# A change to a kernel

A Trainium2 kernel in raw Bass. Each change is traced through the code before it is run; then its result is given, and at the end why.

## The inputs

From the reference program:

~~~python
D_MODEL = 2048
BATCH = 1
SEQ = 512
DEPTH = 2
CHUNK = 64
N_MEM = 256
N_EVEN = (DEPTH + 1) // 2
N_ODD = DEPTH // 2
EPS = 1e-6
A_HEADS = 8
A_HEAD_DIM = 128
A_WIDTH = A_HEADS * A_HEAD_DIM
A_CONV = 4
B_HEADS = 8
B_QK_DIM = 64
B_QK_WIDTH = B_HEADS * 2 * B_QK_DIM
B_V_DIM = 2 * B_QK_DIM
B_WIDTH = B_HEADS * B_V_DIM
Q_BLOCK = 128
ROPE_THETA = 10000.0
C_WIDTH = D_MODEL
C_CONV = 3
M_HEADS = 4
M_HEAD_DIM = 128
M_WIDTH = M_HEADS * M_HEAD_DIM
AB_SIZES = (3 * A_WIDTH, A_WIDTH, A_HEADS, A_HEADS, B_QK_WIDTH, B_QK_WIDTH, B_WIDTH, B_WIDTH)
AB_IN = 4 * A_WIDTH + 2 * A_HEADS + 2 * B_QK_WIDTH + 2 * B_WIDTH
AB_OUT = A_WIDTH + B_WIDTH
kernel_name = 'hybrid_gdn_diffattn_shortconv_trunk'
_drawn_inputs = setup_inputs
def setup_inputs(seed: int = 0) -> dict:
    key = jax.random.key(seed)
    ks = jax.random.split(key, 22)
    f32 = jnp.float32
    def normal(k, shape, scale):
        return jax.random.normal(k, shape, f32) * scale
    def gain(k, shape):
        return 1.0 + normal(k, shape, 0.05)
    dt = jnp.exp(jax.random.uniform(ks[10], (N_EVEN, A_HEADS), f32, math.log(1e-3), math.log(1e-1)))
    return {
        'x': normal(ks[0], (BATCH, SEQ, D_MODEL), 1.0),
        'mem': normal(ks[1], (BATCH, N_MEM, D_MODEL), 1.0),
        'norm_pre': gain(ks[2], (DEPTH, D_MODEL)),
        'norm_post': gain(ks[3], (DEPTH, D_MODEL)),
        'xattn_norm_pre': gain(ks[4], (DEPTH, D_MODEL)),
        'xattn_norm_post': gain(ks[5], (DEPTH, D_MODEL)),
        'mem_norm': gain(ks[6], (DEPTH, D_MODEL)),
        'ab_w_in': normal(ks[7], (N_EVEN, D_MODEL, AB_IN), D_MODEL ** -0.5),
        'a_conv': normal(ks[8], (N_EVEN, A_CONV, 3 * A_WIDTH), A_CONV ** -0.5),
        'a_A_log': jnp.log(jax.random.uniform(ks[9], (N_EVEN, A_HEADS), f32, 1.0, 16.0)),
        'a_dt_bias': jnp.log(jnp.expm1(dt)),
        'a_out_norm': gain(ks[11], (N_EVEN, A_HEAD_DIM)),
        'b_lambda': normal(ks[12], (N_EVEN, 4, B_QK_DIM), 0.1),
        'b_out_norm': gain(ks[13], (N_EVEN, B_V_DIM)),
        'ab_w_out': normal(ks[14], (N_EVEN, AB_OUT, D_MODEL), AB_OUT ** -0.5),
        'c_w_in': normal(ks[15], (N_ODD, D_MODEL, 4 * C_WIDTH), D_MODEL ** -0.5),
        'c_conv': normal(ks[16], (N_ODD, C_CONV, C_WIDTH), C_CONV ** -0.5),
        'c_w_out': normal(ks[17], (N_ODD, C_WIDTH, D_MODEL), C_WIDTH ** -0.5),
        'm_w_q': normal(ks[18], (DEPTH, D_MODEL, 2 * M_WIDTH), D_MODEL ** -0.5),
        'm_w_kv': normal(ks[19], (DEPTH, D_MODEL, 2 * M_WIDTH), D_MODEL ** -0.5),
        'm_w_o': normal(ks[20], (DEPTH, M_WIDTH, D_MODEL), M_WIDTH ** -0.5),
    }
def setup_inputs(seed=0):
    import zlib
    import numpy as np
    out = dict(_drawn_inputs(seed))
    spreads = {}
    factors = {}
    for name, (base, spread) in spreads.items():
        noise = np.random.default_rng([zlib.crc32(name.encode()), seed]).standard_normal(out[name].shape)
        drawn = base * np.exp(spread * noise) if base else spread * noise
        out[name] = jnp.asarray(drawn.astype(out[name].dtype))
    for name, factor in factors.items():
        out[name] = (out[name] * factor).astype(out[name].dtype)
    return out
~~~

## The kernel

This version passes the check below. Parts that the changes do not touch are left out, as marked.

~~~python
import concourse.bass as bass
import concourse.mybir as mybir
import math
from contextlib import ExitStack
import numpy as np
F32, F32R = mybir.dt.float32, mybir.dt.float32r
ALU, ACT, AX = mybir.AluOpType, mybir.ActivationFunctionType, mybir.AxisListType
P = 128
T, D, MEM = 512, 2048, 256
KT = D // P
TT = T // P
EPS = 1e-6
# ... lines 13 to 27 left out
C_Q0, P_Q0 = C_OUT0 + 8, P_OUT0 + 2
C_O0, P_O0 = C_Q0 + 16, P_Q0 + 4
C_C, P_C = C_O0 + 8, P_O0 + 8
C_OUT1, P_OUT1 = C_C + 16, P_C + 4
C_Q1, P_Q1 = C_OUT1 + 8, P_OUT1 + 2
C_O1, P_O1 = C_Q1 + 16, P_Q1 + 4
# ... lines 34 to 50 left out
class Steps:
    def __init__(self, sem, book):
        self.sem, self.book, self.n, self.i = sem, book, 0, 0
    def round(self, i):
        self.n, self.i = 0, i
    def did(self, name=None):
        self.n += 1
        if name is not None:
            self.book[name] = self.n
        self.book["/"] = max(self.book.get("/", 0), self.n)
        return self.sem, 1
    def __call__(self, name, i=0):
        return self.sem, i * self.book.get("/", 0) + self.book.get(name, 1)
    def last(self):
        return self.sem, self.i * self.book.get("/", 0) + self.n
# ... lines 66 to 96 left out
def split_ahead(split, tiles_, k, c0):
    if k in tiles_:
        split(c0 + tiles_.index(k) + 3)
# ... lines 100 to 114 left out
S_FIRST = (0, 6, 34, 40)
# ... lines 116 to 118 left out
HT = T // 2
# ... lines 120 to 127 left out
def evacs(q, name):
    return 12 * q + ("p1", "v5a", "v5", "C11", "C22a", "C22", "base_a", "base", "C12a", "C12", "C21a", "C21").index(name) + 1
def hops_at(names, slots, lo, hi):
    return [n for n, s in zip(names, slots) if lo <= s < hi]
def build(nc, books, dram):
    ctx = ExitStack()
    with ctx:
        sb = lambda name, width, dt=F32: ctx.enter_context(nc.sbuf_tensor(name, [P, width], dt))
        sem = lambda name: ctx.enter_context(nc.semaphore(name))
        steps = lambda name: Steps(sem(name), books.setdefault(name, {}))
# ... lines 138 to 149 left out
        t_v5 = sb("fifth", HT)
# ... lines 151 to 230 left out
        corner_of = lambda j, f, h: dst(j)[:, f * T + h * HT:f * T + (h + 1) * HT]
        p1, v5, base = const[:, P:P + HT], t_v5[:, :], kept_base
        v7 = const[:, P + HT:P + HT + T]
# ... lines 234 to 244 left out
        four = lambda t, k, h: t.rearrange("p (k n) -> p k n", n=T)[:, k:k + 4, h * HT:(h + 1) * HT]
        fourths = lambda b: Y[:, 10 * T + 4 * b * HT:10 * T + 4 * (b + 1) * HT].rearrange("p (k n) -> p k n", n=HT)
        turned_o = nc.alloc_sbuf_tensor_at("turned_third_out", [P, KT * T // 2], F32R, offset=work_at + 4 * (KT + 1) * T)
        third_out = work[:, (KT + 1) * T:(KT + 9) * T]
        own_fourths = lambda b: Y[:, (4 + 2 * b) * T:(6 + 2 * b) * T].rearrange("p (k n) -> p k n", n=HT)
        fourths_out = lambda r, b: own_fourths(b) if r == 0 else own_fourths(0) if b else four(Y, 8, 0)
        sq_out = lambda r, k: ((square_home[:, :], rs[:, :])[k % 2] if r == 0 else
                               Y[:, (14 + k % 2) * T:(15 + k % 2) * T] if r == 2 and k < 12 else
                               sqt[:, (k % 2) * T:(k % 2 + 1) * T])
        out_corner = lambda n, f, h: Y[:, (2 * n + f) * T + h * HT:(2 * n + f) * T + (h + 1) * HT]
# ... lines 255 to 257 left out
        def moving(q, pos, kt):
# ... lines 259 to 262 left out
            else:
                k, h = ((kt, 0), (kt + 8, 0), (kt + 8, 1), (kt, 1))[(0, 3, 5, 6).index(pos)]
                both = H_both.rearrange("p (a k n) -> p a k n", a=2, n=T)[:, :, k, h * HT:(h + 1) * HT]
# ... lines 266 to 268 left out
        high_half, low_half = (lambda t: t[:, 0:HT]), (lambda t: t[:, HT:T])
        bank = lambda pair, n, width=T: acc[2 * (pair % 2) + n][:, 0:width]
        head2 = lambda t: t.rearrange("p (h n) -> p h n", h=2)
        tiles = lambda t: t.rearrange("p (t n) -> p t n", n=P)
        over_tiles = lambda t, n: t.unsqueeze(1).broadcast_to([P, n, P])
        over_row = lambda t, n, w: t.unsqueeze(2).broadcast_to([P, n, w])
        psum_tiles = lambda m: m[:, :, :].rearrange("p b (t n) -> p (b t) n", n=P)
        flat = lambda m: m[:, :, :].rearrange("p b n -> p (b n)")
        halves = lambda t: t.rearrange("p (t a n) -> p t a n", a=2, n=CH)
        wq_q = wq.rearrange("p (t n) -> p t n", n=4 * CH)[:, :, CH:3 * CH]
        wq_w = wq.rearrange("p (t a n) -> p t a n", a=4, n=CH)[:, :, 0:4:3, :]
        xt = lambda k: X[:, bass.ds(k * T, T)]
        yt = lambda k: Y[:, bass.ds(k * T, T)]
        mem_k = lambda k: mem_in_sb[:, k * MEM:(k + 1) * MEM]
        mem_h = lambda H, l, k: H[:, l * KT * MEM + k * MEM:l * KT * MEM + (k + 1) * MEM]
        mkt = lambda l, h: mk[:, (l * MH + h) * MEM:(l * MH + h + 1) * MEM]
        params_in, consts_in, tables_in, gate_in, reloaded, reloaded2, out_done = (
            sem(n) for n in ("params_in", "consts_in", "tables_in", "gate_in", "reloaded", "reloaded2", "out_done"))
        gain_in = sem("gain_in")
        x_in, mem_in = [sem(f"x_in{k}") for k in range(KT)], [sem(f"mem_in{g}") for g in range(4)]
        raw_in = [sem(f"raw_in{n}") for n in range(RAW_SLOTS)]
        hi_ready, lo_ready, chunk_used = sem("hi_ready"), sem("lo_ready"), sem("chunk_used")
        acc_free = sem("acc_free")
        blocks_out, blocks_in, inverse_out, inverse_in = (sem(n) for n in ("blocks_out", "blocks_in", "inverse_out", "inverse_in"))
        const_set = sem("const_set")
        decay_out, decay_in = sem("decay_out"), sem("decay_in")
        s_in = {(r, n): sem(f"wino_{r}_{n}_in") for r in ("r0", "r1", "r2") for n in range(2)}
        a22_in, s3_in = sem("wino_a22_in"), sem("wino_s3_in")
        s_sum = {name: sem(f"wino_{name}_summed") for name in ("S1", "S2", "S3", "S4")}
        s_hi, s_lo, s_used = (sem(f"wino_{n}") for n in ("hi", "lo", "used"))
        s_p1, s_p7, s_c11, s_ev = (sem(f"wino_{n}") for n in ("p1", "p7", "c11", "evacuated"))
        turn_scaled, turn_in, turn_hi, turn_lo = (sem(f"turned_{n}") for n in ("scaled", "sums", "hi", "lo"))
        x_kept, y_kept, x_back, x_back2 = (sem(n) for n in ("x_kept", "y_kept", "x_back", "x_back2"))
        early_set, early_done = sem("early_set"), sem("early_done")
        y_back = [sem(f"y_back{k}") for k in range(KEPT_Y)]
        SM, SA, SV, SG = steps("start_mm"), steps("start_act"), steps("start_vec"), steps("start_pool")
        EA, EV = steps("evac_act"), steps("evac_vec")
        GM, GA, GV, GG = steps("delta_mm"), steps("delta_act"), steps("delta_vec"), steps("delta_pool")
        BM, BA, BV, BG = steps("attn_mm"), steps("attn_act"), steps("attn_vec"), steps("attn_pool")
        MM, MA, MV, MG = steps("mem_mm"), steps("mem_act"), steps("mem_vec"), steps("mem_pool")
        OA, OG = steps("outproj_act"), steps("outproj_pool")
        ZA, ZV = steps("split_act"), steps("split_vec")
        NM, NA, NV, NG = steps("norm_mm"), steps("norm_act"), steps("norm_vec"), steps("norm_pool")
        CM, CA, CV = steps("cross_mm"), steps("cross_act"), steps("cross_vec")
        VA, VV = steps("conv_act"), steps("conv_vec")
        TA, TV = steps("z_act"), steps("z_vec")
        WA, WV = steps("wino_act"), steps("wino_vec")
        YA, YV = steps("last_in_act"), steps("last_in_vec")
        FM, FA, FV, FG = steps("final_mm"), steps("final_act"), steps("final_vec"), steps("final_pool")
        block = ctx.enter_context(nc.Block())
        LAYERS_Q, LAYERS_O, P_Q, P_O = (C_Q0, C_Q1), (C_O0, C_O1), (P_Q0, P_Q1), (P_O0, P_O1)
        @block.sync
        def _(sp):
            sp.dma_start(par[:, :], dram["parameters"]).then_inc(params_in, 16)
            def load(w, block, g, n=0):
                if isinstance(n, int):
                    g, n = g + 16 * n, 0
                if g >= RAW_SLOTS:
                    sp.wait_ge(lo_ready, 16 * n + g - RAW_SLOTS + 1)
                c = g % RAW_SLOTS
                sp.dma_start(raw[:, c * CW:(c + 1) * CW], w[bass.ds(P * block, P), :]).then_inc(raw_in[c], 16)
            def load_pair(w, block, g, n=0):
                for c in range(4):
                    load(w, block + c, g + c, n)
            def ab_loads(like, n=0):
                block = 4 * ((16 + like - 4 if like >= 4 else like) + n)
                for j, sec in enumerate((3072, 0, 1024, 2048)):
# ... lines 336 to 463 left out
            for c in (0, 2):
                after_pairs(S_FIRST[1], c)
                j, kt0 = opening_chunk(c)
                load(dram["m_w_q"], 4 * j + kt0 // 4, C_Q0 + c)
# ... lines 468 to 470 left out
            load(dram["m_w_q"], 4 * opening_chunk(1)[0] + opening_chunk(1)[1] // 4, C_Q0 + 1)
            residual_back(0, 1)
            after_pairs(S_FIRST[1], 3)
            load(dram["m_w_q"], 4 * opening_chunk(3)[0] + opening_chunk(3)[1] // 4, C_Q0 + 3)
# ... lines 475 to 501 left out
            for c in (0, 2, 1, 3):
                j, kt0 = opening_chunk(c)
                after_pairs(S_FIRST[3], c)
                load(dram["m_w_q"], 16 + 4 * j + kt0 // 4, C_Q1 + c)
# ... lines 506 to 521 left out
        def _(act):
            is_split = set()
            def split(g, n=0):
                if isinstance(n, int):
                    g, n = g + 16 * n, 0
                    if g >= CHUNKS or g in is_split:
                        return
                    is_split.add(g)
                c, s = g % RAW_SLOTS, g % SPLIT_SLOTS
                act.wait_ge(raw_in[c], 16 * (g // RAW_SLOTS + 1) + 16 * (16 // RAW_SLOTS) * n)
                if g >= SPLIT_SLOTS:
                    act.wait_ge(chunk_used, 16 * n + g - SPLIT_SLOTS + 1)
                act.activation(w_hi[:, s * CW:(s + 1) * CW], raw[:, c * CW:(c + 1) * CW], ACT.Copy)\
                    .then_inc(hi_ready, 1)
# ... lines 536 to 545 left out
            def start_square(k):
                act.activation(sq_in[:, k * T:(k + 1) * T], xt(k), ACT.Square).then_inc(*SA.did(f"sq{k}"))
# ... lines 548 to 555 left out
            act.wait_ge(early_done, 1)
# ... lines 557 to 571 left out
            def delta(name, i):
                if name == "begin":
                    GA.round(i)
                    act.wait_ge(*EV("s11", i))
                    for a in range(2):
                        act.activation(halves(sq)[:, :, 1 - a, :], halves(qc)[:, :, a, :], ACT.Square)\
# ... lines 578 to 580 left out
                elif name == "tr":
                    act.wait_ge(*GM("tr", i))
                    act.wait_ge(decay_out, 16)
                    for h in range(2):
                        for t in range(TT):
                            n, o = h * TT + t, slice(h * T + t * P, h * T + (t + 1) * P)
                            act.activation(c_t[:, o], M[h][:, t * P:(t + 1) * P], ACT.Square,
# ... lines 588 to 614 left out
                elif name[0] == "s":
# ... lines 616 to 621 left out
                    if c % 2:
                        act.wait_ge(*GA.last())
                        for h in range(2):
                            n, o = h * TT + t, slice(h * T + t * P, h * T + (t + 1) * P)
                            act.activation(c_t[:, o], o_tok[:, o], ACT.Square, accum_out=stat[:, n:n + 1])\
# ... lines 627 to 630 left out
            def attn(name, i):
# ... lines 632 to 658 left out
                elif name in ("b03", "b13"):
                    act.wait_ge(*BM(name, i))
                    for t in range(TT):
                        o = slice(t * P, (t + 1) * P)
                        act.activation(o_sq[:, o], M[3][:, o], ACT.Square, accum_out=stat[:, t:t + 1])\
# ... lines 664 to 678 left out
            def mem_squares(g):
# ... lines 680 to 682 left out
                act.activation(tanh_t, mem_in_sb[:, 4 * g * MEM:4 * (g + 1) * MEM], ACT.Square)\
# ... lines 684 to 790 left out
            def out_square(r, n, pair):
                for j in range(2):
                    final = (n, j) == (7, 1)
                    act.wait_ge(*((chunk_used, done_at(pair)) if final else (acc_free, 2 * pair + j + 1)))
                    if n:
                        act.wait_ge(*OG(f"a{2 * n + j - 2}", r))
                    act.activation(sqt[:, j * T:(j + 1) * T], bank(pair, j) if final else yt(2 * n + j), ACT.Square)\
                        .then_inc(*OA.did(f"s{2 * n + j}"))
            def out_phase(r, c0, p0, per):
                OA.round(r)
# ... lines 801 to 808 left out
            def norm(r):
# ... lines 810 to 812 left out
                for k in range(KT):
# ... lines 814 to 817 left out
                    act.activation(yt(k), xt(k), ACT.Square).then_inc(*NA.did(f"sq{k}"))
                    split_ahead(split, ACT_AHEAD, k, (C_Q0, C_C, C_Q1)[r])
# ... lines 820 to 869 left out
            def product_copy(i, ready):
                q, pos = divmod(i, 7)
                if pos == 1:
                    act.wait_ge(s_used, i)
                    if q:
                        act.wait_ge(s_ev, evacs(q - 1, "C21"))
                    act.activation(p1, high_half(s_bank(q, 0)), ACT.Copy).then_inc(s_p1, 1)
                elif pos == 2:
                    act.wait_ge(s_used, i)
                    if q:
                        act.wait_ge(s_ev, evacs(q - 1, "base"))
                    act.activation(v7, s_bank(q, 1), ACT.Copy).then_inc(s_p7, 1)
                elif pos == 4:
                    act.wait_ge(s_used, i)
                    for sem_, at_ in ready:
                        act.wait_ge(sem_, at_)
                    act.activation(corner(q, 0, 0), high_half(s_bank(q, 3)), ACT.Copy).then_inc(s_c11, 1)
            def turned_high_out(r, b, n):
                if n == 0:
                    act.wait_ge(turn_in, 8 * r + 4 * b + 2)
                    to, of = four(turned_x, 4 * b, 0), before_first(b)
                elif n == 1:
                    act.wait_ge(turn_in, 8 * r + 4 * b + (3 if r else 4))
                    to, of = four(turned_x, 4 * b + 8, 0), before_second(b)
                elif n == 2:
                    act.wait_ge(turn_in, 8 * r + 4 * b + 1)
                    to, of = four(turned_o, 4 * b, 0), four(third_out, 4 * b, 1)
                else:
                    act.wait_ge(turn_in, 8 * r + 8)
                    act.wait_ge(chunk_used, S_BASE[r] + 16)
                    to, of = four(H_hi, 4 * b, 1), fourths_out(r, b)
                act.activation(to, of, ACT.Copy, scale=-1.0 if n == 1 else 1.0).then_inc(turn_hi, 1)
            def out_squares(r, k, ready):
                act.wait_ge(*ready)
# ... lines 904 to 909 stand in the diff
                OA.round(r)
                for c in (2, 3, 4):
                    split(c0 + c)
                for n in (2, 0, 1):
                    turned_high_out(r, 0, n)
                split(c0 + 5)
                split(c0 + 6)
                for n in (2, 0, 1):
                    turned_high_out(r, 1, n)
                act.wait_ge(turn_in, 8 * r + 8)
                for k in (0, 1):
                    out_squares(r, k, (acc_free, 2 * p0 + k + 1))
                split(c0 + 7)
                for i in range(first, first + S_SLOTS):
                    s_split(i)
                for i in range(first, end):
                    q, pos = divmod(i, 7)
                    n = q - S_FIRST[r] + 2
                    product_copy(i, [(turn_lo, 8 * r + 8)] + ([OG("a11", r)] if n == 7 else []))
                    if i > first and i + 2 < end:
                        s_split(i + 2)
                    if n == 2 and pos in (1, 2):
                        turned_high_out(r, pos - 1, 3)
                    if pos in (2, 3):
                        k = 2 * n - 4 + pos
                        if n == 7 and pos == 2:
                            act.wait_ge(s_used, end - 7 + 2)
                        out_squares(r, k, (acc_free, 2 * (p0 + 2)) if n == 2 else (s_ev, evacs(q - 1, "C21")))
                    if i >= end - 2:
# ... lines 939 to 945 stand in the diff
            wino_out(0)
            norm(0)
            cross(0)
            out_phase(1, C_O0, P_O0, 1)
            norm(1)
            def turned_high(b, n):
                if n == 0:
                    act.wait_ge(turn_in, 8 + 4 * b + 2)
                    to, of = four(turned_x, 4 * b, 0), before_first(b)
                elif n == 1:
                    act.wait_ge(turn_in, 8 + 4 * b + 4)
                    to, of = four(turned_x, 4 * b + 8, 0), before_second(b)
                elif n == 2:
                    act.wait_ge(turn_in, 8 + 4 * b + 1)
                    to, of = four(turned_y, 4 * b, 0), before_third(b)
                else:
                    act.wait_ge(turn_in, 16)
                    act.wait_ge(chunk_used, C_C + 16)
                    to, of = four(H_hi, 4 * b, 1), fourths(b)
                act.activation(to, of, ACT.Copy, scale=-1.0 if n == 1 else 1.0).then_inc(turn_hi, 1)
            def scaled(kt):
                act.wait_ge(x_kept, 16 * KT)
                act.wait_ge(*NV("lo15", 1))
                for k in (kt, kt + 8):
                    act.activation(xt(k), xt(k), ACT.Copy, scale=pcol("norm_pre", KT + k)).then_inc(turn_scaled, 1)
            def z_tanh(n):
                act.wait_ge(*WV("zr", n))
                act.activation(y_at(n), bb, ACT.Tanh, scale=0.5).then_inc(*WA.did("t"))
            def conv_first():
                for c in range(16):
# ... lines 976 to 992 left out
            def wino_group(n):
                r = n - 1
                WA.round(r)
                for s in range(28):
                    i, j = CONV_I + 28 * r + s, s // 7
                    if j == 3:
                        ready = [WV("cb", r)]
                    elif j == 2:
                        ready = [WV("y", r)]
                    else:
                        ready = [WV("cu" if j == 0 else "conv", r - 1) if r else (acc_free, 2 * (P_C + 4))]
                    product_copy(i, ready)
# ... lines 1005 to 1041 left out
            def last_projection():
                for u, (f, t) in enumerate(LAST_UNITS):
# ... lines 1044 to 1050 left out
                    act.activation(sqt[:, (u % 2) * T:(u % 2 + 1) * T], acc[u % 4][:, :], ACT.Square,
# ... lines 1052 to 1060 left out
        def _(pe):
            pe.wait_ge(early_set, 1)
            for k in range(16):
                early = pe.matmul(M[3], gate_pair[:, 0:P], gate_pair[:, :], start=True, stop=True)
            early.then_inc(early_done, 1)
# ... lines 1066 to 1086 left out
            def chunk(g, pair, kt0, last_kt, width=T, hi=None, lo=None, ready=None, between=None, n=0, first_kt=0):
# ... lines 1088 to 1095 left out
                for k in range(4):
                    kt = kt0 + k
                    if ready is not None:
                        pe.wait_ge(*ready(kt))
# ... lines 1100 to 1109 left out
            def gates(step):
                if step == 0:
                    pe.wait_ge(*SV("gate_lo"))
                    for k in range(KT):
                        x, g = slice(k * T, (k + 1) * T), slice(k * 32, (k + 1) * 32)
                        if k == 2:
# ... lines 1116 to 1119 left out
                            last.then_inc(*SM.did("ss"))
# ... lines 1121 to 1284 left out
            def ab_round(it, like):
                hop, i = (delta, it - 1) if like <= 4 else (attn, it - 5)
                names, slots = (D_HOPS, D_SLOTS) if like <= 4 else (B_HOPS, B_SLOTS)
                for c in range(16):
# ... lines 1289 to 1304 left out
                    chunk(C_AB + 16 * like + c, P_AB + 4 * like + j, kt0, KT - 1, between=between,
                          ready=(lambda kt: SV(f"lo{kt}")) if like == 0 and c < 8 and c % 2 == 0 else None, n=it - like)
# ... lines 1307 to 1321 left out
                        pe.matmul(bank(pair, m), mem_h(H_hi, l, kt)[:, tok], wide(w_hi, k), start=kt == 0, stop=False)
                        pe.matmul(bank(pair, m), mem_h(H_hi, l, kt)[:, tok], wide(w_lo, k), start=False, stop=False)
                        last = pe.matmul(bank(pair, m), mem_h(H_lo, l, kt)[:, tok], wide(w_hi, k), start=False,
                                         stop=kt == KT - 1)
                        if (k, m) == (3, 1):
                            last.then_inc(chunk_used, 2)
                        between(2 * k + m)
            def mem_rms(c, k):
                if (c, k) == (1, 2):
                    pe.wait_ge(*MV("sum3"))
                    pe.wait_ge(acc_free, 2 * P_KV)
                    for m in range(2):
                        last = pe.matmul(acc[2][:, m:m + 1], mem_sum[:, m * P:(m + 1) * P], ones, start=True, stop=True)
                    last.then_inc(*MM.did("ss"))
                elif (c, k) == (3, 0):
                    pe.wait_ge(*MG("pow"))
                    rows(lambda m: acc[3][:, m * P:(m + 1) * P], lambda m: t2[:, m:m + 1], 2).then_inc(*MM.did("rows"))
            for c in range(32):
                l = c // 16
                def between(k):
                    mem_rms(c, k)
                    if k % 2:
                        for name in hops_at(B_HOPS, B_SLOTS, 2 * c + k // 2, 2 * c + k // 2 + 1):
                            attn(name, 3)
                if c == 4:
                    pe.wait_ge(*MV("rms"))
                if c % 16 >= 8:
                    if c % 2 == 0:
                        value_chunks(C_KV + c, P_KV + 3 * l + 2, kv_chunk(l, c % 16)[1], l, between)
                    continue
# ... lines 1352 to 1359 stand in the diff
            def last_chunk(g, pair, kt0, last_kt, r):
                s = g % SPLIT_SLOTS
                pe.wait_ge(lo_ready, g + 1)
                if kt0 == 0:
                    pe.wait_ge(acc_free, 2 * (pair - 1))
                for j in range(2):
                    for k in range(4):
                        kt = kt0 + k
                        o = s * CW + k * 256 + j * P
                        x = slice(kt * T, (kt + 1) * T)
                        pe.matmul(bank(pair, j), w_hi[:, o:o + P], H_hi[:, x], start=kt == 0, stop=False)
                        pe.matmul(bank(pair, j), w_hi[:, o:o + P], H_lo[:, x], start=False, stop=False)
                        last = pe.matmul(bank(pair, j), w_lo[:, o:o + P], H_hi[:, x], start=False, stop=kt == last_kt)
                    if j == 0:
                        last.then_inc(*NM.did("last0"))
                    else:
                        last.then_inc(chunk_used, 1)
                    if j == int(last_kt < KT - 1):
                        pe.wait_ge(*OG("a13", r))
                        ss_part(acc_sq, True, False)
            def two_chunks(g, pair, ready):
                for half in range(2):
                    for n in range(2):
                        s = (g + n) % SPLIT_SLOTS
                        if half == 0:
                            pe.wait_ge(lo_ready, g + n + 1)
                            pe.wait_ge(acc_free, 2 * (pair + n - 1))
                        for kt in (2 * half, 2 * half + 1):
                            pe.wait_ge(*ready(kt))
                            x = slice(kt * T, (kt + 1) * T)
                            for j in range(2):
                                o = s * CW + kt * 256 + j * P
                                pe.matmul(bank(pair + n, j), w_hi[:, o:o + P], H_hi[:, x], start=kt == 0, stop=False)
                                pe.matmul(bank(pair + n, j), w_hi[:, o:o + P], H_lo[:, x], start=False, stop=False)
                                last = pe.matmul(bank(pair + n, j), w_lo[:, o:o + P], H_hi[:, x], start=False, stop=kt == 3)
                        if half == 1:
                            last.then_inc(chunk_used, 1)
            def out_phase(r, c0, p0, per, ready):
                NM.round(r)
                at = (0, 4, 8, 12)
                if per == 1:
                    two_chunks(c0, p0, ready)
                for n in range(0 if per > 1 else 2, 8):
                    for c in range(per):
                        if n == 7 and c == per - 1:
                            last_chunk(c0 + per * n + c, p0 + n, 4 * c, 4 * per - 1, r)
                        else:
                            chunk(c0 + per * n + c, p0 + n, at[c], 4 * per - 1, ready=ready if n == 0 else None, first_kt=at[0])
# ... lines 1408 to 1415 stand in the diff
                high = lambda kt: NA(f"hi{kt}", r) if kt > 1 else NV(f"hi{kt}", r)
                pe.wait_ge(acc_free, 2 * p0)
                for q in range(4):
                    pe.wait_ge(lo_ready, c0 + 2 * q + 2)
                    for k in range(4):
                        kt = 4 * q + k
                        x = slice(kt * T, (kt + 1) * T)
                        at_ = lambda n, j: ((c0 + 2 * q + n) % SPLIT_SLOTS) * CW + k * 256 + j * P
                        pe.wait_ge(*high(kt))
                        if kt == KT - 1:
                            pe.wait_ge(*NV(f"lo{kt}", r))
                            for n, j in ((0, 0), (0, 1), (1, 0), (1, 1)):
                                o = at_(n, j)
                                pe.matmul(bank(p0 + n, j), w_hi[:, o:o + P], H_hi[:, x], start=False, stop=False)
                                pe.matmul(bank(p0 + n, j), w_lo[:, o:o + P], H_hi[:, x], start=False, stop=False)
                                last = pe.matmul(bank(p0 + n, j), w_hi[:, o:o + P], H_lo[:, x], start=False, stop=True)
                                if j == 1:
                                    last.then_inc(chunk_used, 1)
                            continue
                        for n, j in ((0, 0), (0, 1), (1, 0), (1, 1)):
                            o = at_(n, j)
                            pe.matmul(bank(p0 + n, j), w_hi[:, o:o + P], H_hi[:, x], start=kt == 0, stop=False)
                            pe.matmul(bank(p0 + n, j), w_lo[:, o:o + P], H_hi[:, x], start=False, stop=False)
                        pe.wait_ge(*NV(f"lo{kt}", r))
                        for n, j in ((0, 0), (0, 1), (1, 0), (1, 1)):
                            o = at_(n, j)
                            last = pe.matmul(bank(p0 + n, j), w_hi[:, o:o + P], H_lo[:, x], start=False,
                                             stop=kt == KT - 1)
                            if k == 3 and j == 1:
                                last.then_inc(chunk_used, 1)
            def next_rms(r, c, k):
                if (c, k) == (9, 3):
# ... lines 1448 to 1450 left out
                    last.then_inc(*NM.did("ss2"))
                if (c, k) == (10, 1):
                    pe.wait_ge(*NG("pow2", r))
                    rows(lambda t: M[1][:, t * P:(t + 1) * P], lambda t: powed[:, t:t + 1], TT)\
                        .then_inc(*NM.did("rows2"))
# ... lines 1456 to 1490 left out
            def last_projection():
                def part(u, first, end):
# ... lines 1493 to 1522 left out
                for u in range(3):
                    part(u, 0, 2)
                for u in range(len(LAST_UNITS)):
                    part(u, 2 if u < 3 else 0, 4)
                    for k in (2 * u, 2 * u + 1) if u < 8 else ():
                        turned(k)
            def wino_product(q, pos):
# ... lines 1530 to 1534 left out
                if pos in (0, 1, 2):
# ... lines 1536 to 1539 left out
                    if q > 1:
                        pe.wait_ge(s_ev, evacs(q - 2, ("C11", "C21", "C12")[pos]))
                elif pos == 4:
                    pe.wait_ge(s_p7, q + 1)
                else:
                    pe.wait_ge(s_ev, evacs(q, {3: "p1", 5: "v5", 6: "C22"}[pos]))
# ... lines 1546 to 1560 left out
            def wino_out(r, c0, p0, at, ready):
                NM.round(r)
                for n in range(2):
                    for c in range(4):
                        chunk(c0 + 4 * n + c, p0 + n, at[c], KT - 1, ready=ready if n == 0 else None, first_kt=at[0])
# ... lines 1566 to 1568 left out
                pe.wait_ge(*OG("a13", r))
                ss_part(acc_sq, True, False).then_inc(*NM.did("last0"))
# ... lines 1571 to 1589 left out
        def _(dve):
            TTO, STT, TS = dve.tensor_tensor, dve.scalar_tensor_tensor, dve.tensor_scalar
            is_split = set()
            def split(g, n=0):
                if isinstance(n, int):
                    g, n = g + 16 * n, 0
                    if g >= CHUNKS or g in is_split:
                        return
                    is_split.add(g)
                c, s = g % RAW_SLOTS, g % SPLIT_SLOTS
                dve.wait_ge(hi_ready, 16 * n + g + 1)
                TTO(w_lo[:, s * CW:(s + 1) * CW], raw[:, c * CW:(c + 1) * CW],
                    w_hi[:, s * CW:(s + 1) * CW].bitcast(F32), ALU.subtract).then_inc(lo_ready, 1)
            dve.memset(gate_pair[:, :].bitcast(F32), 0.5).then_inc(early_set, 1)
# ... lines 1604 to 1625 left out
            dve.wait_ge(*SM("ss"))
# ... lines 1627 to 1886 left out
            def mem_rms(c):
                if c == 2:
                    dve.wait_ge(*MM("ss"))
# ... lines 1890 to 1986 left out
                    attn("begin_k" if c == TURN_K else "begin", 3)
                if c in (4, 8, 20, 24):
                    take_keys(c // 4 - 1)
                for name in hops_at(B_HOPS, B_SLOTS, 2 * c, 2 * c + 2):
                    attn(name, 3)
                if c >= 24:
                    split_input(0, xt, C_OUT0, c - 24, c - 23)
            def out_phase(r, c0, p0, per):
                def take(n):
                    if n < 7:
                        dve.wait_ge(chunk_used, done_at(p0 + n))
                    for j in range(2):
                        if n == 7:
                            dve.wait_ge(*(OA("s15", r) if j else NM("last0", r)))
                        dve.tensor_copy(yt(2 * n + j), bank(p0 + n, j)).then_inc(acc_free, 1)
                for n in range(8):
                    for c in range(per):
                        split(c0 + per * n + c + 1)
                        if c == 0 and n:
                            take(n - 1)
                for c in (1, 2):
                    split(c0 + 8 * per + c)
                take(7)
            def norm(r):
                NV.round(r)
                dve.wait_ge(*NM("ss", r))
                if r == 2:
                    dve.wait_ge(*SV("eps_rows"))
                    STT(out=stat[:, 0:4], in0=M[0][:, 0:4], scalar=1.0 / D, in1=eps_rows, op0=ALU.mult, op1=ALU.add)\
# ... lines 2016 to 2021 stand in the diff
                layer, next_layer = r // 2, (0, 1, 1, 1)[r]
                def scaled(k):
                    STT(out=yt(k), in0=yt(k), scalar=pcol(post, layer * KT + k), in1=M[1], op0=ALU.mult, op1=ALU.mult)\
                        .then_inc(*NV.did(f"y{k}"))
                def whole(k):
                    dve.wait_ge(*NV(f"y{k}", r))
                    TTO(xt(k), xt(k), yt(k), ALU.add).then_inc(*NV.did(f"x{k}"))
                    dve.wait_ge(*NV.last())
                    TS(H_hi[:, k * T:(k + 1) * T], xt(k), pcol(pre, next_layer * KT + k), None, ALU.mult)\
                        .then_inc(*NV.did(f"hi{k}"))
                    low(k)
                def low(k):
                    dve.wait_ge(*(NA(f"hi{k}", r) if k > 1 else NV.last()))
                    STT(out=H_lo[:, k * T:(k + 1) * T], in0=xt(k), scalar=pcol(pre, next_layer * KT + k),
                        in1=H_hi[:, k * T:(k + 1) * T].bitcast(F32), op0=ALU.mult, op1=ALU.subtract)\
                        .then_inc(*NV.did(f"lo{k}"))
                dve.wait_ge(acc_free, 2 * (P_OUT0 + 2, P_O0 + 8, P_OUT1 + 2, P_O1 + 8)[r])
                scaled(0)
                if r in (0, 2):
                    dve.wait_ge((reloaded, None, x_back)[r], 16 * 8)
                whole(0)
                scaled(1)
                scaled(2)
                whole(1)
                for k in range(3, KT + 2):
                    if k < KT:
                        scaled(k)
                    if k == 3 or k > 4:
                        low(k - 1 if k == 3 else k - 2)
                    split_ahead(split, VECTOR_AHEAD, k, (C_Q0, C_C, C_Q1)[r])
                dve.wait_ge(*NA("sq15", r))
            def sum_squares(r, c):
# ... lines 2054 to 2058 left out
                if c == 9:
                    dve.wait_ge(*NM("ss2", r))
# ... lines 2061 to 2064 left out
            def next_rows(r):
                dve.wait_ge(*NM("rows2", r))
# ... lines 2067 to 2187 left out
            def use_conv(n, j):
                dve.wait_ge(acc_free, 2 * (P_C + j + 1) + 8 * n)
                for k in range(2):
# ... lines 2191 to 2204 left out
                    elif j == 3:
# ... lines 2206 to 2209 left out
                        STT(out=yt(2 * n + k), in0=cv[:, o], scalar=0.5, in1=bb[:, o], op0=ALU.mult, op1=ALU.mult)\
# ... lines 2211 to 2224 left out
            def evacuate_product(q, pos):
# ... lines 2226 to 2231 left out
                if pos == 0:
                    dve.wait_ge(s_p1, q + 1)
                    TTO(p1, low, p1, ALU.add).then_inc(s_ev, 1)
                elif pos == 2:
                    dve.wait_ge(s_ev, evacs(q, "p1"))
                    TTO(v5, high, p1, ALU.add).then_inc(s_ev, 1)
                    dve.wait_ge(s_ev, evacs(q, "v5a"))
                    TTO(v5, low, v5, ALU.add).then_inc(s_ev, 1)
                elif pos == 3:
                    dve.wait_ge(s_c11, q + 1)
                    TTO(c00, low, c00, ALU.add).then_inc(s_ev, 1)
                elif pos == 4:
                    dve.wait_ge(s_ev, evacs(q, "v5"))
                    TTO(v5, high, v5, ALU.add).then_inc(s_ev, 1)
                    dve.wait_ge(s_ev, evacs(q, "C22a"))
                    STT(out=c11, in0=low, scalar=-1.0, in1=v5, op0=ALU.mult, op1=ALU.subtract).then_inc(s_ev, 1)
                    dve.wait_ge(s_ev, evacs(q, "C22"))
                    dve.wait_ge(s_p7, q + 1)
                    TTO(base, c11, high_half(v7), ALU.add).then_inc(s_ev, 1)
                    dve.wait_ge(s_ev, evacs(q, "base_a"))
                    TTO(base, base, low_half(v7), ALU.add).then_inc(s_ev, 1)
                elif pos == 5:
                    dve.wait_ge(s_ev, evacs(q, "base"))
                    TTO(c01, high, base, ALU.subtract).then_inc(s_ev, 1)
                    dve.wait_ge(s_ev, evacs(q, "C12a"))
                    TTO(c01, low, c01, ALU.add).then_inc(s_ev, 1)
                elif pos == 6:
                    TTO(p1, high, p1, ALU.add).then_inc(s_ev, 1)
                    dve.wait_ge(s_ev, evacs(q, "C21a"))
                    STT(out=c10, in0=low, scalar=-1.0, in1=p1, op0=ALU.mult, op1=ALU.subtract).then_inc(s_ev, 1)
# ... lines 2262 to 2287 left out
            def take_out(pair, n):
                dve.wait_ge(chunk_used, done_at(pair))
                for j in range(2):
                    dve.tensor_copy(yt(2 * n + j), bank(pair, j)).then_inc(acc_free, 1)
            def wino_out(r):
                first, end = 7 * S_FIRST[r], 7 * S_FIRST[r + 1]
                c0, p0, after = ((C_OUT0, P_OUT0, C_Q0), None, (C_OUT1, P_OUT1, C_Q1))[r]
                for c in (2, 3) if r == 0 else ():
                    split(c0 + c)
                turned_sums_out(r, 0)
                split(c0 + 4)
                split(c0 + 5)
                take_out(p0, 0)
                turned_sums_out(r, 1)
                split(c0 + 6)
                turned_low_out(r, 0)
                split(c0 + 7)
                turned_low_out(r, 1)
                for i in range(first, first + S_SLOTS):
                    s_split(i)
                for i in range(first, end):
                    if i > first:
                        evacuate_product((i - 1) // 7, (i - 1) % 7)
                        if i + 2 < end:
                            s_split(i + 2)
                    q, pos = divmod(i, 7)
                    if pos in (0, 2):
                        weight_sum(q, ("S2", "S4")[pos // 2])
                    if i == first:
                        take_out(p0 + 1, 1)
                    if q == S_FIRST[r] and pos in (1, 2):
# ... lines 2319 to 2326 stand in the diff
            cross(0, 0)
            norm(1)
            def turned_sums(b):
                (low0, low1), (high0, high1) = ([four(X, 4 * b + k, h) for h in range(2)] for k in (0, 8))
                dve.wait_ge(turn_scaled, 8 * (b + 1))
                TTO(before_third(b), high1, low1, ALU.subtract).then_inc(turn_in, 1)
                TTO(before_first(b), low0, low1, ALU.subtract).then_inc(turn_in, 1)
                dve.wait_ge(turn_in, 8 + 4 * b + 2)
                TTO(before_second(b), high1, before_first(b), ALU.add).then_inc(turn_in, 1)
                dve.wait_ge(turn_in, 8 + 4 * b + 3)
                TTO(fourths(b), before_second(b), high0, ALU.subtract).then_inc(turn_in, 1)
            def turned_low(b):
                for n in (2, 0, 1):
                    of = (before_first, before_second, before_third)[n](b)
                    home_, k = (turned_y if n == 2 else turned_x), 4 * b + (0, 8, 0)[n]
                    dve.wait_ge(turn_hi, 8 + 3 * b + (2, 0, 1).index(n) + 1)
                    STT(out=four(home_, k, 1), in0=of, scalar=-1.0 if n == 1 else 1.0,
                        in1=four(home_, k, 0).bitcast(F32), op0=ALU.mult, op1=ALU.subtract).then_inc(turn_lo, 1)
            def fourth_low(b):
                dve.wait_ge(turn_hi, 8 + 6 + b + 1)
                TTO(four(H_lo, 4 * b, 1), fourths(b), four(H_hi, 4 * b, 1).bitcast(F32), ALU.subtract).then_inc(turn_lo, 1)
            def conv_first():
                for c in range(16):
                    for k in (c + 1, c + 2) if c == 8 else (c + 1 + (c > 8),):
                        if k < 16:
                            split(C_C + k)
                    if c in (5, 8):
                        if c == 5:
                            split(C_C + 8)
                            split(C_C + 9)
# ... lines 2357 to 2376 left out
            def conv_step(n, step):
# ... lines 2378 to 2381 left out
                if step == 15:
                    dve.wait_ge(s_ev, evacs(q + 1, "C21"))
# ... lines 2384 to 2394 left out
                elif step == 22:
                    dve.wait_ge(*WV.last())
                    dve.wait_ge(s_ev, evacs(q + 2, "C21"))
                    TTO(cv, cv, bb, ALU.mult).then_inc(*WV.did("cb"))
            def finish(n, step):
                if step == 1:
                    if n:
                        dve.wait_ge(s_ev, evacs(S_FIRST[1] + 4 * n - 1, "C21"))
# ... lines 2403 to 2453 left out
        def _(pool):
# ... lines 2455 to 2509 left out
            for r in range(3):
                OG.round(r)
# ... lines 2512 to 2516 left out
                else:
                    pool.wait_ge(*NM("ss2", r - 1))
                pool.memset(acc_sq, 0.0).then_inc(*OG.did())
                for k in range(KT - 2):
# ... lines 2521 to 2524 left out
                    pool.wait_ge(*OA(f"s{k}", r))
                    pool.wait_ge(*OG.last())
                    pool.tensor_tensor(acc_sq, acc_sq, sq_out(r, k), ALU.add)\
                        .then_inc(*OG.did(f"a{k}"))
                pool.wait_ge(*NV("stat", r))
                power(stat, powed, 4).then_inc(*NG.did("pow"))
                for k in range(KT):
# ... lines 2532 to 2536 left out
                    pool.tensor_tensor(xt(k), xt(k), yt(k), ALU.add).then_inc(*NG.did(f"x{k}"))
# ... lines 2538 to 2548 left out
def done_at(pair):
    for p0, c0, n, per in ((P_O1, C_O1, 8, 1), (P_Q1, C_Q1, 4, 4), (P_OUT1, C_OUT1, 2, 4), (P_C, C_C, 32, 4),
# ... lines 2551 to 2575 left out
def kernel(x, mem, norm_pre, norm_post, xattn_norm_pre, xattn_norm_post, mem_norm, ab_w_in, a_conv, a_A_log,
# ... lines 2577 to 2603 left out
    for final in (False, True):
# ... lines 2605 to 2615 left out
~~~

## The check

Each version is built for the chip and then run in the instruction-level simulator with its race detector on. The run must end, and the outputs must be finite and agree with the reference within bounds. A version can fail by a data race, a semaphore race, a deadlock, NaN or inf, wrong values, a read of memory that it has not written, or a refusal by the build. The simulator fills memory that was never written with NaN and refuses most reads of bytes that still belong to an earlier tile.

## Change 1, to the kernel above

~~~diff
--- before.py
+++ after.py
@@ -904,6 +904,11 @@
                 if k > 1:
                     act.wait_ge(*OG(f"a{k - 2}", r))
                 act.activation(sq_out(r, k), yt(k), ACT.Square).then_inc(*OA.did(f"s{k}"))
+            def half_square(r, h, ready):
+                act.wait_ge(*ready)
+                act.wait_ge(*OG("a13", r))
+                act.activation(sq_out(r, 15)[:, h * HT:(h + 1) * HT], yt(15)[:, h * HT:(h + 1) * HT], ACT.Square)\
+                    .then_inc(*OA.did(f"s15{h}"))
             def wino_out(r):
                 first, end = 7 * S_FIRST[r], 7 * S_FIRST[r + 1]
                 c0, p0, after = ((C_OUT0, P_OUT0, C_Q0), None, (C_OUT1, P_OUT1, C_Q1))[r]
@@ -939,7 +944,8 @@
                         act.wait_ge(s_used, i)
                         split(after + i - end + 2)
                 out_squares(r, 14, (s_ev, evacs(S_FIRST[r + 1] - 1, "C12")))
-                out_squares(r, 15, (s_ev, evacs(S_FIRST[r + 1] - 1, "C21")))
+                half_square(r, 1, (s_ev, evacs(S_FIRST[r + 1] - 1, "C12")))
+                half_square(r, 0, (s_ev, evacs(S_FIRST[r + 1] - 1, "C21")))
                 act.wait_ge(s_used, end)
                 split(after + 2)
             split_input(0, xt, C_OUT0, 8)
@@ -1352,8 +1358,8 @@
                 chunk(C_KV + c, P_KV + 3 * l + c % 16 // 4, 4 * (c % 4), KT - 1, width=MEM, between=between,
                       ready=(lambda kt: MV(f"lo{l}{kt}")) if c % 16 < 4 else None,
                       hi=lambda k: mem_h(H_hi, l, k), lo=lambda k: mem_h(H_lo, l, k))
-            def ss_part(part, first, final):
-                for t in range(TT):
+            def ss_part(part, first, final, tiles_=range(TT)):
+                for t in tiles_:
                     last = pe.matmul(M[0][:, t:t + 1], part[:, t * P:(t + 1) * P], ones, start=first and t == 0,
                                      stop=final, skip_group_check=True)
                 return last
@@ -1408,8 +1414,14 @@
             def norm(r):
                 pe.wait_ge(*OA("s14", r))
                 ss_part(sq_out(r, 14), False, False)
-                pe.wait_ge(*OA("s15", r))
-                ss_part(sq_out(r, 15), False, True).then_inc(*NM.did("ss"))
+                if r == 1:
+                    pe.wait_ge(*OA("s15", r))
+                    ss_part(sq_out(r, 15), False, True).then_inc(*NM.did("ss"))
+                else:
+                    pe.wait_ge(*OA("s151", r))
+                    ss_part(sq_out(r, 15), False, True, (2, 3))
+                    pe.wait_ge(*OA("s150", r))
+                    ss_part(sq_out(r, 15), False, True, (0, 1)).then_inc(*NM.did("ss"))
                 pe.wait_ge(*NG("pow", r))
                 rows(lambda t: M[1][:, t * P:(t + 1) * P], lambda t: powed[:, t:t + 1], TT).then_inc(*NM.did("rows"))
             def opening(r, c0, p0):
@@ -2016,6 +2028,9 @@
                         .then_inc(*NV.did("stat"))
                 else:
                     TS(stat[:, 0:4], M[0][:, 0:4], 1.0 / D, EPS, ALU.mult, ALU.add).then_inc(*NV.did("stat"))
+                if r != 1:
+                    split((C_Q0, None, C_Q1)[r] + 1)
+                    split((C_Q0, None, C_Q1)[r] + 2)
                 dve.wait_ge(*NM("rows", r))
                 post = ("norm_post", "x_post", "norm_post", "x_post")[r]
                 pre = ("x_pre", "norm_pre", "x_pre", None)[r]
@@ -2319,8 +2334,6 @@
                         fourth_low_out(r, pos - 1)
                 split(after)
                 evacuate_product(S_FIRST[r + 1] - 1, 6)
-                split(after + 1)
-                split(after + 2)
             split_input(0, xt, C_OUT0, 8)
             wino_out(0)
             norm(0)
~~~

### Trace

1. The diff, hunk by hunk.
 - ACT, new `half_square(r, h, ready)`: reads half h of `yt(15)` in Y, writes the same half of `sq_out(r, 15)`, increments OA as `s15{h}`.
 - ACT `wino_out` tail: `out_squares(r, 15, ...)` becomes `half_square` for h=1 (waiting on C12) and then for h=0 (waiting on C21).
 - PE `ss_part`: new argument `tiles_`; the columns are those of `M[0]`.
 - PE `norm`: r=1 keeps `s15`; other rounds wait on `s151` (tiles 2, 3), then on `s150` (tiles 0, 1).
 - DVE `norm`: two splits added after `stat` when `r != 1`; they touch raw, w_hi, w_lo, hi_ready and lo_ready.
 - DVE `wino_out`: `split(after + 1)` and `split(after + 2)` removed from the end.

2. Does half 1 of `yt(15)` exist when C12 is done? `out_corner(n, f, h)` is `Y[:, (2 * n + f) * T + h * HT:...]`. For n=7, f=1 this is tile 15, with h=0 in columns 0 to 255 and h=1 in columns 256 to 511. In `evacs`, C22 is number 6, C12 is 10 and C21 is 12 of the product's 12 increments. `c11` is written by the C22 instruction, and the later DVE instructions wait on it: `dve.wait_ge(s_ev, evacs(q, "C22"))` comes before the base, and the base before C12a. So `s_ev` at C12 covers C22, provided `c11` is corner (1,1), as its name and the base formula indicate; its definition is left out. The other half waits for C21, the last write. Closed.

3. Does the write of `sq_out(r, 15)` overtake a reader? For r=0 it is `rs`, for r=2 it is `sqt[:, T:2T]`. The previous user of that slot in either round is k=13, read by Pool's `a13`. `act.wait_ge(*OG("a13", r))` stands in both halves. ScalarE may use any SBUF operands here; 256 columns are legal. Closed by that wait.

4. PE operands: tiles (2, 3) are columns 256 to 511, matching h=1, and (0, 1) match h=0. `first` is False in both calls, so `start=first and t == 0` is False; each call accumulates onto columns that `acc_sq` opened through `ss_part(acc_sq, True, False)`. `start` still arises only at t=0 of that opening call, because the default `tiles_` is `range(TT)`. By the Trainium skill's PSUM page, `last_mm` has no observable effect, so `stop` on the two parts separately changes nothing on the accumulate bits. Closed.

5. DVE splits. `(C_Q0, None, C_Q1)[r] + 1` for r=3 would be an index error. The same function evaluates `(C_Q0, C_C, C_Q1)[r]` inside its k loop on every call, so `norm` cannot be called with r=3 in the passing code. For r=0 and r=2 the chunks are `after + 1` and `after + 2`, as before, since `after` is C_Q0 or C_Q1. Can the later position block? DVE now waits for `NM("ss")` first, then for hi_ready of `after + 2`. ACT issues `split(after + 2)` after `act.wait_ge(s_used, end)`, which depends on products and not on DVE's `norm`. PE consumes these chunks in `opening`, whose `lo_ready` waits follow PE's `norm`; the rows come from Pool's power after `stat`, which is issued before the splits. Each split still finds its w_hi through hi_ready in order: `after`, then +1, then +2. The loader's printed wait for raw slots looks back RAW_SLOTS chunks. No cycle is seen in the printed lines here; the middle of the SP stream is left out.

6. The OA counts. `did` does `self.n += 1`, stores `book[name] = n`, and keeps `book["/"]` as the maximum n over all rounds. A wait uses `i * book["/"] + book[name]`. So every OA round that another follows must make as many increments as the longest. Is that still so?
 - `wino_out` before the change: k = 0 and 1 before the loop; n from 2 to 7 with `k = 2 * n - 4 + pos` and pos 2, 3 gives 2 to 13; then 14 and 15. Total 16.
 - Now: s0 to s14 make 15, then `s151` is number 16 and `s150` is number 17. Total 17.
 - Round 1 uses `out_phase(1, C_O0, P_O0, 1)`, whose `out_square` does s0 to s15. Total 16. Part of that function (801 to 808) is left out, but an extra `did` there would have made "/" 17 in the passing version, while round 0 made only 16, and the waits of later rounds would not have added up. So round 1 makes 16, and the diff does not add to it.
 So `book["/"]` is now 17, while the three rounds make 17, 16 and 17.

7. Values by round.
 - Round 0: base 0. `OA("s151", 0)` = 16, `OA("s150", 0)` = 17. Actual increments reach 17. Met.
 - Round 1: base expected 17, actual 17. `OA("s15", 1)` = 17 + 16 = 33, actual 33 after s15. Met; DVE's `take(7)` wait and PE's `norm(1)` wait pass.
 - Round 2: base expected 34, actual 33. Every wait of round 2 is one increment too high.
 Does `Steps.round` repair this? It is `self.n, self.i = 0, i`, with no increment of the semaphore. Not repaired.

8. Does round 2 stop at once, or only at its end? Pool's wait for s0 is 34 + 1 = 35; s0 brings 34 and s1 brings 35. ACT issues s0 and s1 with no wait on OG (`if k > 1`), so `a0` runs. s2 waits on `a0`, giving 36, which is Pool's wait for s1. In the middle, s7 waits on `a5`, which waited for OA 34 + 6 = 40, reached when s6 finishes at 33 + 7 = 40. The chain limps on. `a13` waits for 34 + 14 = 48, reached when s14 finishes (33 + 15 = 48); s14 itself needs `a12`, which needed 47, reached by s13. Then `half_square(2, 1)` waits on `a13`, runs and brings 49; `half_square(2, 0)` brings 50. Late waits are only stricter, so this chain introduces no overlap of accesses.

9. The end of round 2 on PE. `OA("s14", 2)` = 34 + 15 = 49, met by s151. `OA("s151", 2)` = 34 + 16 = 50, met by s150. `OA("s150", 2)` = 34 + 17 = 51. The total of OA increments over all rounds is 17 + 16 + 17 = 50. Nothing brings the 51st: Pool's loop is `for r in range(3)`, and the printed uses of OA are these three rounds. PE stands at that wait, so `NM.did("ss")` of round 2 never happens, and DVE stands at `dve.wait_ge(*NM("ss", r))`. Pool then lacks `NV("stat", 2)`. The run cannot end.

10. Other places: `books` is filled in a first pass and read in the second (`for final in (False, True)`), so the names `s150` and `s151` exist, and `s15` remains from round 1. This does not alter the maximum of 17.

11. Weighing. Data accesses, halves and accumulate flags hold on the printed lines. The fault is the unequal round length of OA: a wait for 51 on a semaphore that ends at 50. It is certain on every schedule and comes at the second layer's output norm; before it, waits are exact or too strict. The forecast is a hang.

Verdict before the run: it deadlocks (chance of passing: 4 in 100).

### Result

The version deadlocked.

~~~text
DeadlockException: Deadlock detected!
simulate(): machine quiescent with 10 timeline(s) still parked — deadlock:
  Core 0: ACT waits for PL, PL waits for ACT.
  The program has branches, so an instruction said to be still to come may never run.
  Core 0: ACT is stuck at I-4150 (EventSemaphore, just before kernel.py:869): wino_S3_summed (Sem153) is 544 and must be >= 560. PL I-22101 (DMACopy, kernel.py:2520) would add 16, but comes 3 instructions after I-22096, where PL is stuck; 5 more instructions would add to it.
  Core 0: PL is stuck at I-22096 (EventSemaphore, just before kernel.py:2540): outproj_act (Sem198) is 35 and must be >= 36. ACT I-4175 (Activation, kernel.py:906) would add 1, but comes 17 instructions after I-4150, where ACT is stuck; 14 more instructions would add to it.
  Core 0: PE is stuck at I-15037 (EventSemaphore, just before kernel.py:1565): wino_hi (Sem155) is 239 and must be >= 240. ACT I-4151 (Activation, kernel.py:869) would add 1, but comes 1 instruction after I-4150, where ACT is stuck; 40 more instructions would add to it.
  Core 0: DVE is stuck at I-21050 (TensorTensor, kernel.py:2230): wino_hi (Sem155) is 239 and must be >= 240. ACT I-4151 (Ac
~~~

## Trying a fix

Steps 6 and 7 found it: outproj_act (OA) holds 35 after s1 of round 2, and Pool wants 34 + 2 = 36. Step 8's "limps on" is false: before s2, ACT needs Pool's wino_S3_summed at 560. Round 1 must supply a 17th increment.

~~~diff
--- before.py
+++ after.py
@@ -795,5 +795,9 @@
                     if n:
                         act.wait_ge(*OG(f"a{2 * n + j - 2}", r))
-                    act.activation(sqt[:, j * T:(j + 1) * T], bank(pair, j) if final else yt(2 * n + j), ACT.Square)\
+                    w, of = (HT, bank(pair, j)) if final else (T, yt(2 * n + j))
+                    if final:
+                        act.activation(sqt[:, j * T + HT:(j + 1) * T], of[:, HT:T], ACT.Square)\
+                            .then_inc(*OA.did("s151"))
+                    act.activation(sqt[:, j * T:j * T + w], of[:, 0:w], ACT.Square)\
                         .then_inc(*OA.did(f"s{2 * n + j}"))
             def out_phase(r, c0, p0, per):
~~~

Round 1 now squares its last tile in two halves, so rounds 0, 1 and 2 each bring 17 and OA ends at 51, which `s150` of round 2 needs. In round 1 `s15` becomes 34 and still follows both halves, so DVE's `take(7)` and PE's `norm(1)` read nothing early. Names s0 to s14 keep their counts. The remaining risk is a fault in round 2's tail, which the failing run never reached, though round 0 has the same form. Chance of passing: 90 in 100.

The patched version passed the check.

The run confirms that the patch ends the deadlock, and that round 2's tail passes the check too; the patched version was not run on a chip. It cures the unequal rounds and keeps both half squares. It gives up no overlap that the code shows: round 1 issues one more activation. "Round 1 must supply a 17th increment" is false: bringing rounds 0 and 2 back to 16 is another place to mend.

## Why change 1 failed

The deciding rule is in the code: `did` keeps `"/"` as the longest round, and a `Steps` wait multiplies it by the round index, so every round that comes before a round that is waited for must increment as often as the longest. Before the change rounds 0, 1 and 2 made 16 each, and that protected these waits. The same semaphores run on the chip, so by the code it would hang there too (not run).

The trace in hindsight. The forecast of a hang was right. Steps 6 and 7 decided it: 17, 16, 17 increments, so round 2's waits stand one too high.

Step 8 is false: "The chain limps on". Its passage over the left-out Pool lines and `s_split` body was unmarked guesswork.

Step 11 is false on the place, "a wait for 51 on a semaphore that ends at 50" at the output norm: the run stops earlier, at Pool's wait for s1. The 51 of step 9 is sound arithmetic but never reached, and step 9 is false on where the engines stand: PE is not at the `s150` wait nor DVE at `NM("ss", r)`; both wait for `wino_hi`.

Step 6 inferred 16 for round 1 across lines that it said were left out; the count in the message confirms it. The patched version shows that step 5's moved splits are sound in the simulator.

To carry over. When an increment is added to a counter whose waits add the step's number to the round index times the longest round's count, recount every round; a round of another path that is one short makes later waits too high. Then follow the waiting engine's next instructions, since one too strict wait can close a cycle at once.
